# A change to a kernel

A Trainium2 kernel in raw Bass. Each change is traced through the code before it is run; then its result is given, and at the end why.

## The inputs

From the reference program:

~~~python
D_MODEL = 1024
BATCH = 1
SEQ = 256
DEPTH = 1
N_META = 16
CHUNK = 128
PAD_FRONT = CHUNK - N_META
D_MIX = D_MODEL
RET_HEADS = 4
RET_DK = D_MIX // 2 // RET_HEADS
RET_DV = D_MIX // 2 // RET_HEADS
MLSTM_HEADS = 4
MLSTM_DH = D_MIX // 2 // MLSTM_HEADS
CONV_K = 5
N_EXPERTS = 16
EC_CAPACITY = 2
D_FF = 128 * ((8 * D_MODEL // 3 + 127) // 128)
ROPE_BASE = 10000.0
EPS = 1e-6
NEG = -1e30
RET_QK = RET_HEADS * RET_DK
RET_V = RET_HEADS * RET_DV
ML_W = MLSTM_HEADS * MLSTM_DH
N_GATES = 4 * MLSTM_HEADS
PROJ_SIZES = (RET_QK, RET_QK, RET_V, RET_V, ML_W, ML_W, ML_W, ML_W, N_GATES)
PROJ_COLS = sum(PROJ_SIZES)
SPLIT_AT = tuple(int(s) for s in np.cumsum(PROJ_SIZES)[:-1])
DEPTH_2 = 2
N_EVEN = (DEPTH_2 + 1) // 2
N_ODD = DEPTH_2 // 2
NEG_INF = -1e30
Q_BLOCK = 128
FOX_WIDTH = D_MODEL // 2
FOX_HEAD_DIM = 64
FOX_HEADS = FOX_WIDTH // FOX_HEAD_DIM
SC_WIDTH = D_MODEL - FOX_WIDTH
SC_GROUPS = SC_WIDTH // 64
SC_K = 3
LRU_WIDTH = D_MODEL
LRU_BW = 256
RG_CONV_K = 4
def setup_inputs(seed=0):
    out = dict(first_inputs(seed))
    for name, value in second_inputs(seed + 1).items():
        if name != "x":
            out[name + "_2"] = value
    return out
def setup_inputs(seed=0):
    import zlib
    import numpy as np
    out = dict(_drawn_inputs(seed))
    spreads = {}
    factors = {'conv_b': 4.062,
     'g_mix_post_2': 2.719,
     'g_cross_pre_2': 3.533,
     'g_cross_post_2': 3.046,
     'g_ffn_pre_2': 2.792,
     'g_ffn_post_2': 4.259,
     'c_conv_b_2': 4.679,
     'c_b_a_2': 60.135,
     'c_b_i_2': 23.503}
    for name, (base, spread) in spreads.items():
        noise = np.random.default_rng([zlib.crc32(name.encode()), seed]).standard_normal(out[name].shape)
        drawn = base * np.exp(spread * noise) if base else spread * noise
        out[name] = jnp.asarray(drawn.astype(out[name].dtype))
    for name, factor in factors.items():
        out[name] = (out[name] * factor).astype(out[name].dtype)
    return out
~~~

## The kernel

This version passes the check below. Parts that the changes do not touch are left out, as marked.

~~~python
from contextlib import ExitStack
import numpy as np
import concourse.bass as bass
from concourse import mybir
P = 128
F32 = mybir.dt.float32
F32R = mybir.dt.float32r
U32 = mybir.dt.uint32
ALU = mybir.AluOpType
ACT = mybir.ActivationFunctionType
AX = mybir.AxisListType
D = 1024
KT = D // P
# ... lines 14 to 19 left out
EXP = 16
CAP = 2 * T // EXP
DFF = 2816
FT = DFF // P
# ... lines 24 to 27 left out
SLOTS = 11
# ... lines 29 to 31 left out
ESLOTS = 8
DOWN_END = [-(-DFF * (g + 1) // D) for g in range(ESLOTS)]
DOWN_SLOT = [(D * (j + 1) - 1) // DFF for j in range(FT)]
# ... lines 35 to 48 left out
        _at += _n
B_A_AT = P * VEC_AT["c_b_a_2"][0] + VEC_AT["c_b_a_2"][1]
LAM_AT = P * VEC_AT["c_lam_2"][0] + VEC_AT["c_lam_2"][1]
# ... lines 52 to 59 stand in the diff
    return 4 * sum(at < e or (at == e and (what == "gate" or stage == "down")) for at, what in KV_STAGES)
def constants():
    p = np.arange(P)[:, None]
    f = np.float32
    c = {}
    c["ident"] = np.eye(P, dtype=f)
# ... lines 66 to 95 left out
def build(nc, t, out):
    with ExitStack() as ctx:
# ... lines 98 to 103 left out
        def S(name):
            if name not in sems:
                sems[name] = ctx.enter_context(nc.semaphore(name))
            return sems[name]
        bank = [ctx.enter_context(nc.psum_tensor(f"bank{i}", [P, 512], F32)) for i in range(8)]
        W = sb("weight_ring", SLOTS * SLOT)
        ident = sb("ident", P)
        ones = sb("ones", P)
# ... lines 112 to 129 left out
        def z(cols, at=None):
            if at is None:
                at = cursor[0]
                cursor[0] += cols
            assert at + cols <= ARENA, (at, cols)
            return Z[:, at:at + cols]
        def tiles(ap, n):
            return ap.rearrange("p (t n) -> p t n", t=n)
# ... lines 138 to 216 left out
        aff = z(TT * EXP, 24896)
        u2 = z(KT * T, 19456)
# ... lines 219 to 229 stand in the diff
        rank = z(TT, 24576)
        o = 21808
# ... lines 232 to 280 left out
        for L in range(2):
# ... lines 282 to 285 left out
            for c in range(FT // 2):
                C_CHUNKS += [(f"gate{L}", c), (f"up{L}", c)]
# ... lines 288 to 299 stand in the diff
                self.taken = {"act": 0, "dve": 0}
                self.last = {}
# ... lines 302 to 325 left out
        for L in range(2):
# ... lines 327 to 332 left out
            in_projections([(name, L, c) for c in range(FT // 2) for name in ("gate", "up")], ["dve"] * FT, 2 + 3 * L)
# ... lines 334 to 339 left out
        for name, c in C_CHUNKS:
# ... lines 341 to 346 left out
            elif name == "c_gates":
                entry = C["c_gates", 7]
            elif name[:-1] in ("xq", "gate", "up"):
                entry = C[name[:-1], L, c]
            elif (name, c) in OUT_ENDS:
# ... lines 352 to 368 left out
        def chunk_landed(eng, k):
            s = k % CSLOTS
            eng.wait_ge(landed(s), 16 * (A_USES[s] + B_USES[s] + k // CSLOTS + 1))
# ... lines 372 to 377 left out
        def proj_ready(eng, k):
            eng.wait_ge(S("proj_ready"), k + 1)
        SMALL = {"vectors": 1, "pads": 3, "half_bias": 4, "lru_rate": 5, "lru_pads": 6}
        MIX_GATES, MIX_HEADS = KT + 1, KT + 1
        MEM_TOKENS = 64
        def vec_row_load(eng, tile, name, n):
            at = VEC_AT[name][1]
            src = t[name]
            letters = "abc"[:len(src.shape)]
            flat = src if len(src.shape) == 1 else src.rearrange(" ".join(letters) + " -> (" + " ".join(letters) + ")")
# ... lines 388 to 394 stand in the diff
        MLSTM_C = 0.25 * float(P) ** -0.5
        block = ctx.enter_context(nc.Block())
        @block.sync
        def _(sp):
            x, meta = t["x"][0], t["meta_tokens"]
            xt = tiles(xtok, TT)
            sp.dma_start(xt[META:P, 0, :], x[0:P - META, :]).then_inc(S("tokens_landed"), 16)
            sp.dma_start(xt[0:META, 0, :], meta).then_inc(S("tokens_landed"), 16)
# ... lines 403 to 408 left out
            for k, (name, c) in enumerate(A_CHUNKS):
# ... lines 410 to 412 left out
                sp.dma_start(tiles(raw_slot(k), KT), src[:, :, 256 * c:256 * c + 256]).then_inc(landed(k % CSLOTS), 16)
# ... lines 414 to 440 left out
            def expert_slot(s):
                return W[:, s * DFF:(s + 1) * DFF]
            mem = t["mem_2"][0].rearrange("(i p) n -> p i n", p=P)
            def last_a_use(s):
                lo, hi = s * DFF // CSLOT, ((s + 1) * DFF - 1) // CSLOT
                return max(max(k for k in range(NA) if k % CSLOTS == a) for a in range(lo, min(hi, CSLOTS - 1) + 1)) + 1
            def pair_slot(g):
                return W[:, 2 * g * DFF:2 * (g + 1) * DFF]
            def rows_of(name, e):
                return t[name][0][e:e + 1].rearrange("a (p t) n -> p (a t n)", p=P)
            def first_gate_load(s):
                sp.dma_start(expert_slot(s), rows_of("w_gate", 0)[:, s * DFF:(s + 1) * DFF]).then_inc(landed(s), 16)
            def pair_load(name, e, g):
                sp.dma_start(pair_slot(g), rows_of(name, e)[:, 2 * g * DFF:2 * (g + 1) * DFF]).then_inc(landed(g), 16)
# ... lines 455 to 458 left out
            def last_down_load():
                src = rows_of("w_down", EXP - 1)
                at = 2 * (PAIRS - 2) * DFF
                sp.dma_start(W[:, at:at + DFF], src[:, at:at + DFF]).then_inc(landed(PAIRS - 2), 16)
                sp.dma_start(W[:, at + DFF:at + 2 * DFF], src[:, at + DFF:at + 2 * DFF]).then_inc(landed(2 * (PAIRS - 2) + 1), 16)
                g = PAIRS - 1
                sp.wait_ge(S("up_used"), 8 * EXP)
                mid = (ESLOTS - 1) * DFF
                sp.dma_start(W[:, 2 * g * DFF:mid], src[:, 2 * g * DFF:mid]).then_inc(landed(g), 16)
                sp.dma_start(W[:, mid:LAST_ROWS], src[:, mid:LAST_ROWS]).then_inc(landed(ESLOTS - 1), 16)
                sp.dma_start(W[:, LAST_ROWS:FT * D], src[:, LAST_ROWS:FT * D]).then_inc(S("apart_landed"), 16)
            def next_kv_load(e, stage):
                blocks = kv_blocks_through(e, stage)
                if blocks % 8 == 0 and (e, stage) in KV_STAGES and blocks < KV_BLOCKS:
                    sp.wait_ge(S("kv_used"), blocks)
                    kv_load(blocks // 8)
            def rest_of_expert(e):
# ... lines 476 to 482 stand in the diff
                    if e == EXP - 1 and g == PAIRS - 2:
                        last_down_load()
                        break
                    pair_load("w_down", e, g)
            def ahead_load(slot):
                sp.dma_start(ahead[slot - AHEAD_SLOT], rows_of("w_up", 0)[:, slot * DFF:(slot + 1) * DFF])\
                  .then_inc(S("apart_landed"), 16)
            sp.wait_ge(S("proj_ready"), 2 * last_a_use(0))
# ... lines 491 to 503 stand in the diff
            sp.wait_ge(S("norm_sum"), 1)
            ahead_load(AHEAD_SLOT)
            for s in range(2):
# ... lines 507 to 521 stand in the diff
                    sp.wait_ge(S("down_used"), 8 * e - 8 + 2 * g + 2)
                    pair_load("w_gate", e, g)
                rest_of_expert(e)
            def chunk_source(name, c):
# ... lines 526 to 542 left out
                if name == "gate":
                    return gu_w[:, :, col]
                if name == "up":
                    return gu_w[:, :, DFF + 256 * c:DFF + 256 * c + 256]
# ... lines 547 to 556 left out
            for k, (name, c) in enumerate(C_CHUNKS):
                if k < CSLOTS:
                    g = min(g for g in range(ESLOTS) if DOWN_END[g] * D >= (k + 1) * CSLOT)
# ... lines 560 to 563 left out
                sp.dma_start(tiles(raw_slot(k), src.shape[1]), src).then_inc(landed(k % CSLOTS), 16)
# ... lines 565 to 586 left out
        def _(pool):
            pool.wait_ge(landed(0), 16)
# ... lines 589 to 601 left out
            for n in range(H * TT):
# ... lines 603 to 615 left out
                pool.tensor_tensor(blk, blk, ident[0:ROWS[i], 0:ROWS[i]], ALU.add).then_inc(S("pool_mixer"), 1)
# ... lines 617 to 630 left out
            pool.wait_ge(S("utok_ready"), 2 * TT)
            pool.memset(choice_tables, 0.0).then_inc(S("pool_steps"), 1)
            pool.wait_ge(S("pool_steps"), 1)
# ... lines 634 to 640 left out
            last.then_inc(S("pool_steps"), 1)
            for q in range(1, 4):
                pool.wait_ge(S("norm_squares"), KT + q + 1)
                pool.wait_ge(S("pool_steps"), q + 1)
                pool.tensor_tensor(mem_squares[:, 0:512], mem_squares[:, 0:512], mem_squares[:, 512 * q:512 * q + 512], ALU.add)\
                    .then_inc(S("pool_steps"), 1)
            pool.wait_ge(S("pool_steps"), 5)
            pool.tensor_tensor(mem_squares[:, 0:256], mem_squares[:, 0:256], mem_squares[:, 256:512], ALU.add).then_inc(S("pool_steps"), 1)
# ... lines 649 to 651 left out
        def _(pe):
# ... lines 653 to 656 left out
            for n in range(24):
                pe.matmul(bank[7][:, 0:P], ones[:], ones[:], start=True, stop=True)
            pe.wait_ge(S("tokens_landed"), 32)
            for n in range(10):
                pe.matmul(bank[7][:, 0:P], ones[:], ones[:], start=True, stop=True)
            def turn_x(i, j):
                return pe.transpose(bank[i][:, P * j:P * j + ROWS[j]], xnorm[0:ROWS[j], j, P * i:P * i + P],
                                    ident[0:ROWS[j], 0:ROWS[j]])
# ... lines 665 to 672 left out
            for j, n in enumerate(VEC_COUNT):
                last = pe.transpose(bank[7][:, T + P * j:T + P * j + n], vrow[0:n, P * j:P * j + P], ident[0:n, 0:n])
# ... lines 675 to 751 left out
            for n in range(2 * H):
                project_tile(16 + n)
                if n == 4:
                    pe.wait_ge(S("values_taken"), TT)
                    pe.wait_ge(S("gate_rows_ready"), 1)
                    for j in range(TT):
                        last = pe.transpose(bank[4][0:ROWS[j], 8 * j:8 * j + 8], Bb[0:8, P * j:P * j + ROWS[j]], ident[0:8, 0:8])
# ... lines 759 to 771 left out
            def scores(q, k, gate, sem):
                pe.wait_ge(*gate)
# ... lines 774 to 779 left out
            def head_sum(src, dst_bank, sem):
                pe.matmul(bank[dst_bank][:, 0:T], ones[:], src, start=True, stop=True).then_inc(S(sem), 1)
# ... lines 782 to 792 left out
            for n in range(8):
# ... lines 794 to 807 left out
                if d == 0:
                    pe.matmul(bank[3][:, 0:P], ones[:], pt[:, 0, 0:P], start=True, stop=True)
                    last = pe.matmul(bank[3][:, P:T], ones[:], key_sum[:, P:T], start=True, stop=True)
                else:
                    pe.matmul(bank[3][:, 0:P], ones[:], key_sum[:, 0:P], start=True, stop=True)
                    pe.matmul(bank[3][:, P:T], ones[:], pt[:, 2, P:T], start=True, stop=False)
                    last = pe.matmul(bank[3][:, P:2 * P], ones[:], pt[:, 1, P:2 * P], start=False, stop=True)
# ... lines 815 to 822 left out
            def ret_scores(h):
# ... lines 824 to 826 left out
                elif h == 1:
# ... lines 828 to 902 left out
            def rows_of_u(n):
                j, half = n // 2, n % 2
                b = UTOK_BANKS[n]
                for i in range(4):
                    last = pe.transpose(bank[b][0:ROWS[j], P * i:P * i + P], u23[:, 4 * half + i, P * j:P * j + ROWS[j]], ident[:])
                last.then_inc(S("utok_ready"), 1)
            def token_sums():
                for j in range(TT):
                    last = pe.matmul(bank[7][0:ROWS[j], j:j + 1], SQ[:, P * j:P * j + ROWS[j]], ones[:, 0:1],
# ... lines 912 to 923 left out
            token_sums().then_inc(S("norm_sum"), 1)
# ... lines 925 to 930 left out
            for n in range(2 * TT):
                if n == 4:
                    pe.wait_ge(S("aff_ready"), 1)
                    a3 = tiles(aff, TT)
                    for m in range(TT):
                        last = pe.transpose(bank[7][:, P * m:P * m + ROWS[m]], a3[0:ROWS[m], m, 0:1].to_broadcast([ROWS[m], P]),
                                            ident[0:ROWS[m], 0:ROWS[m]])
                    last.then_inc(S("affT_ready"), 1)
                    for m in range(TT):
# ... lines 940 to 958 stand in the diff
                last.then_inc(S("utok_ready"), 1)
            def choice_rows():
                pe.wait_ge(S("choice_steps"), 3)
                for at, src in ((EXP, picked), (0, running)):
                    for j in range(TT):
                        c = 288 + 2 * EXP * j + at
                        last = pe.transpose(bank[5][0:ROWS[j], c:c + EXP], src[0:EXP, P * j:P * j + ROWS[j]], ident[0:EXP, 0:EXP])
# ... lines 966 to 987 left out
            def kv_block(n):
                piece, values, c = n // 8, n // 4 % 2, n % 4
                m3 = tiles(mm[:, 2048 * (piece // 4):2048 * (piece // 4) + 2048], KT)
# ... lines 991 to 997 left out
                for a in range(2):
                    for i in range(2):
                        m = m3[:, 2 * (piece % 4) + i, :]
# ... lines 1001 to 1006 left out
            def rows_to_features():
                for i in range(4):
                    last = pe.transpose(bank[7][:, P * i:P * i + P], xs_tok[:, P * i:P * i + P], ident[:])
                last.then_inc(S("xs_ready"), 1)
            def hidden(e, first_bank, sem, use):
                for s in range(ESLOTS):
# ... lines 1013 to 1018 stand in the diff
                    w = W[:, s * DFF:(s + 1) * DFF]
                    if e == 0 and use == 1:
                        pe.wait_ge(landed(s), 16 * (A_USES[s] + 1))
                    elif e == 0 and s >= AHEAD_SLOT:
# ... lines 1023 to 1028 stand in the diff
                        pair_landed(pe, e, s // 2, use)
                    w = w.rearrange("p (f j) -> p f j", j=FT)
                    for c, (lo, hi) in enumerate(HCHUNKS):
                        for half in range(2):
                            last = pe.matmul(bank[first_bank + c][MPAD * half:MPAD * half + MPAD, 0:(hi - lo) * HF],
                                             xs3[:, s, :], w[:, lo:hi, HF * half:HF * half + HF],
                                             start=(s == 0), stop=(s == ESLOTS - 1), skip_group_check=True)
# ... lines 1036 to 1041 stand in the diff
                if t == 0:
                    pe.wait_ge(S("y_taken"), e)
                    pe.wait_ge(S("se_ready"), e)
                elif first_bank == 6:
# ... lines 1046 to 1050 left out
            def gather_first():
                pe.wait_ge(S("utok_taken"), 6)
# ... lines 1053 to 1056 left out
            for b in range(2):
                pe.wait_ge(S("rows_taken"), b + 1)
                if b == 1:
                    pe.wait_ge(S("choice_steps"), 1)
# ... lines 1061 to 1078 stand in the diff
                pe.wait_ge(S("hid_ready"), 3 * e + 3)
                for j in range(HF):
                    if j == 8 and e + 1 < EXP:
                        row_slots(e + 1)
                    last = pe.transpose(bank[j // 4][:, P * (j % 4):P * (j % 4) + P], hid3[:, :, j], ident[:])
                    if j % 4 == 3 or j == HF - 1:
# ... lines 1085 to 1091 stand in the diff
                for j in range(FT):
                    if j < HF and j % 4 == 0:
# ... lines 1094 to 1099 stand in the diff
                            pe.wait_ge(landed(DOWN_SLOT[j]), 32)
# ... lines 1101 to 1107 stand in the diff
                                         W[:, j * D + 512 * half:j * D + 512 * half + 512],
                                         start=(j == 0), stop=(j == FT - 1), skip_group_check=True)
                    if j + 1 in DOWN_END:
                        last.then_inc(S("down_used"), 1)
                    if j % 5 == 4 and kv_blocks(e, "down"):
                        if j == 4:
                            pe.wait_ge(S("xs_taken"), e + 3)
                        kv_block(kv_blocks(e, "down")[j // 5])
            for t in range(2):
                scatter(EXP, t, ACC[0] + 2 * t)
            for n in range(18):
                pe.matmul(bank[7][:, 0:P], ident[:], ident[:], start=True, stop=True)
            xh, xl = tiles(x_high, KT), tiles(x_low, KT)
            def to_features(j, t):
                for half in range(2):
                    pe.wait_ge(S("xn_ready"), 4 * j + 2 * t + half + 1)
                    for i in range(4):
                        at = D * t + 512 * half + P * i
                        last = pe.transpose(feature_bank(j, t, half)[:, P * i:P * i + P], YG[:, at:at + P], ident[:])
# ... lines 1127 to 1171 left out
            def turn(j, b, key):
                pe.wait_ge(S("turn_taken"), 2 * j - 2 + b + 1)
                dst = bank[pj.entries[C[key]][0]]
                for half in range(2):
                    for t in range(2):
                        at = 512 * b + 256 * t + P * half
                        last = pe.transpose(dst[:, 256 * half + P * t:256 * half + P * t + P], YG[:, at:at + P], ident[:])
# ... lines 1179 to 1185 left out
            def out_half(key, j, t, half, y, first=False, last=False, used=False, low_ready=None):
# ... lines 1187 to 1199 left out
                elif used:
# ... lines 1201 to 1238 left out
            def fox_transposes(n):
# ... lines 1240 to 1243 left out
                for b in range(3):
                    last = pe.transpose(bank[7][:, P * b:P * b + P], e[:, P * b:P * b + P], ident[:])
# ... lines 1246 to 1455 left out
        def _(act):
# ... lines 1457 to 1466 left out
            act.dma_start(ident[:], t["ident"]).then_inc(S("ident_landed"), 16)
# ... lines 1468 to 1474 left out
            def cast_a_to(end):
                while cast_a[0] < end:
                    k = cast_a[0]
                    act.wait_ge(landed(k % CSLOTS), 16 * (k // CSLOTS + 1))
                    act.activation(high_slot(k), raw_slot(k), ACT.Copy).then_inc(S("weights_high"), 1)
                    cast_a[0] += 1
            act.wait_ge(S("ones_ready"), 1)
            act.wait_ge(S("tokens_landed"), 32)
            xt = tiles(xtok, TT)
            def x_square(j):
                r = ROWS[j]
                after(act.activation(SQ[0:r, 0:D], xt[0:r, j, :], ACT.Square, scale=1.0 / 32, accum_out=stat[0:r, j:j + 1]))
# ... lines 1487 to 1498 left out
            for i in range(KT):
                act.wait_ge(S("xt_ready"), i + 1)
                act.wait_ge(S("small_ready"), SMALL["vectors"])
                act.activation(mix_high(i), bank[i][:, 0:T], ACT.Copy, scale=vec("mix_norm_g", i)).then_inc(S("mix_high"), 1)
# ... lines 1503 to 1505 left out
            act.activation(gw_high, gw_raw, ACT.Copy).then_inc(S("mix_high"), 1)
# ... lines 1507 to 1533 left out
            def take(k, dst, func=ACT.Copy, scale=1.0, src=None):
# ... lines 1535 to 1538 left out
            def values(dst, first, count):
                d3 = tiles(dst, TT)
                for j in range(TT):
# ... lines 1542 to 1544 left out
                    act.activation(d3[0:ROWS[j], j, :], bank[first + j][0:ROWS[j], :], ACT.Copy).then_inc(S("values_taken"), 1)
            act.wait_ge(S("small_ready"), SMALL["pads"])
            mv_T, mo_T, rq_T, rk_T, rv_T, rg_T = (tiles(x, H) for x in (mvT, moT, rqT, rkT, rvT, rgT))
            for k in range(24):
                if k < 8:
                    take(k, qkp[:, k, PAD:PAD + T])
                elif k < 12:
# ... lines 1552 to 1555 left out
                if 12 <= k < 16:
                    for i in range(2 * k - 24, 2 * k - 22):
                        act.wait_ge(S("xt_ready"), KT + i + 1)
                        act.activation(ht3[:, i, :], bank[6 + i % 2][:, 0:T], ACT.Copy).then_inc(S("stream_taken"), 1)
# ... lines 1560 to 1592 left out
            def hm_square(h):
                act.wait_ge(S("hn_centred"), h + 1)
                act.activation(head_square, hm3[:, h, :], ACT.Square).then_inc(S("hn_squares"), 1)
# ... lines 1596 to 1621 left out
            def ret_take(h):
                act.wait_ge(S("ret_ready"), h + 1)
                act.activation(ret3[:, h, :], bank[3][:, 0:T], ACT.Copy).then_inc(S("ret_taken"), 1)
            def ret_square(h):
                act.wait_ge(S("hn_centred"), H + h + 1)
                act.activation(tiles(ret_squares, H)[:, h, :], ret3[:, h, :], ACT.Square).then_inc(S("hn_squares"), 1)
# ... lines 1628 to 1636 left out
            def head_high(first):
                for n in range(first, first + H):
                    i = H + n if n < H else n - H
                    act.wait_ge(S("y_ready"), n + 1)
                    act.activation(mix_high(i), hm3[:, n, :] if n < H else u3[:, i, :], ACT.Copy).then_inc(S("mix_high"), 1)
# ... lines 1642 to 1661 left out
            for i in range(KT):
                act.wait_ge(S("proj_taken_dve"), i + 1)
                act.activation(SQ[:, T * i:T * i + T], ht3[:, i, :], ACT.Square).then_inc(S("norm_squares"), 1)
                act.activation(u23[:, i, :], ht3[:, i, :], ACT.Copy, scale=vec("ffn_norm_g", i)).then_inc(S("u_ready"), 1)
            act.wait_ge(S("norm_sum"), 1)
# ... lines 1667 to 1679 left out
            for n in range(2 * TT):
                j, half = n // 2, n % 2
                act.wait_ge(S("utok_ready"), n + 1)
# ... lines 1683 to 1692 stand in the diff
                act.wait_ge(S("rows_ready"), count)
                act.activation(xs_tok, bank[6][:], ACT.Copy).then_inc(S("rows_taken"), 1)
            def take_xs(count):
                act.wait_ge(S("xs_ready"), count)
                act.activation(xs.rearrange("p (h i s) -> p h i s", h=2, s=MPAD), bank[7][:].rearrange("p (i h s) -> p h i s", h=2, s=MPAD),
                               ACT.Copy).then_inc(S("xs_taken"), 1)
            act.wait_ge(S("rows_ready"), 1)
            for b in range(2):
                act.activation(xs_tok[:, 256 * b:256 * b + 256], bank[6][:, 256 * b:256 * b + 256], ACT.Copy).then_inc(S("rows_taken"), 1)
            x4 = xs.rearrange("p (h i s) -> p h i s", h=2, s=MPAD)
            for b in range(2):
# ... lines 1704 to 1718 stand in the diff
                    act.activation(th[:, HF * lo:HF * hi], bank[c][:, 0:HF * (hi - lo)], ACT.Tanh, scale=0.5)\
                       .then_inc(S("gate_tanh"), 1)
                log_exp_set()
# ... lines 1722 to 1727 stand in the diff
                if e + 1 < EXP:
                    take_rows(e + 2)
                for b in range(3):
# ... lines 1731 to 1734 left out
                    act.activation(hidT[:, 512 * b:512 * b + n], bank[b][:, 0:n], ACT.Copy).then_inc(S("hidT_taken"), 1)
# ... lines 1736 to 1738 left out
                act.activation(ys, bank[6][:], ACT.Copy).then_inc(S("y_taken"), 1)
# ... lines 1740 to 1742 left out
            def mean_square(j, t, half, src, at):
                s = stat[:, 8 * t + at:8 * t + at + 4]
                junk = SQ[:, 1024 + 512 * half:1536 + 512 * half]
                ins = act.activation(junk, src, ACT.Square, scale=1.0 / 32, accum_out=s[:, half:half + 1])
# ... lines 1747 to 1773 left out
            def take_features(j, t):
                for half in range(2):
                    act.wait_ge(S("feat_ready"), 4 * j + 2 * t + half + 1)
                    act.activation(tiles(x_high, KT)[:, 4 * half:4 * half + 4, P * t:P * t + P],
                                   tiles(feature_bank(j, t, half)[:], 4), ACT.Copy).then_inc(S("hi_ready"), 1)
# ... lines 1779 to 1793 left out
            def cast_weights_to(end):
                while casts[0] < len(split_chunks) and split_chunks[casts[0]] < end:
                    k = split_chunks[casts[0]]
                    chunk_landed(act, k)
                    act.activation(high_slot(k), raw_slot(k), ACT.Copy).then_inc(S("weights_high"), 1)
                    casts[0] += 1
            def take_turned(j, b):
                act.wait_ge(S("turn_ready"), 2 * j - 2 + b + 1)
                act.activation(YG[:, 512 * b:512 * b + 512], acc_bank(j, 0, b)[:], ACT.Copy).then_inc(S("turn_taken"), 1)
            def result_sum(t, half):
# ... lines 1804 to 1806 left out
                act.activation(SQ[:, 1024 + 512 * half:1536 + 512 * half], htok[:, at:at + 512], ACT.Square, scale=1.0 / 32,
# ... lines 1808 to 1811 left out
                else:
# ... lines 1813 to 1815 left out
                    after(act.activation(s[:, 4:5], s[:, 5:6], ACT.Copy, scale=-0.5))
            def both_rates(t):
                s = stat[:, 8 * t:8 * t + 8]
                act.wait_ge(S("x_ready"), 2 * t + 1)
                if t:
                    for half, at in ((0, 2), (1, 7)):
                        act.wait_ge(S("x_ready"), 2 * t + half + 1)
                        ins = act.activation(SQ[:, 1024 + 512 * half:1536 + 512 * half], x2[:, D + 512 * half:D + 512 * half + 512],
                                             ACT.Square, scale=1.0 / 32, accum_out=s[:, at:at + 1])
# ... lines 1825 to 1853 left out
            def conv_high(t):
                act.wait_ge(S("mixed_out"), t // 2 + 1)
                act.activation(y_high[:, 1024 + 256 * t:1536 + 256 * t], fc[:, 256 * t:256 * t + 512], ACT.Copy)\
                   .then_inc(S("value_high"), 1)
            def take_fox_probs(n):
                act.wait_ge(S("pt_ready"), n + 1)
                act.activation(fox_pt[n % 2], bank[7][:, 0:384], ACT.Copy).then_inc(S("pt_taken"), 1)
            fox_softmax(0)
            fox_softmax(1)
            for n in range(8):
# ... lines 1864 to 1871 left out
                if n % 2 == 1:
                    act.wait_ge(S("att_out"), n + 1)
                    tile = n // 2
                    act.activation(y_high[:, 256 * tile:256 * tile + 256], bank[4][:, 0:256], ACT.Copy)\
# ... lines 1876 to 1878 left out
                elif n:
# ... lines 1880 to 1882 left out
            def cross_attention(L):
# ... lines 1884 to 1891 left out
                def take_probs(h):
                    act.wait_ge(S("pt_ready"), n0 + h + 1)
                    act.activation(att_pt[(n0 + h) % 2], bank[6][:], ACT.Copy).then_inc(S("pt_taken"), 1)
                def take_values(h):
                    act.wait_ge(S("att_out"), n0 + h + 1)
                    act.activation(y_high[:, 512 * h:512 * h + 512], bank[7][:], ACT.Copy).then_inc(S("mixed_high"), 1)
# ... lines 1898 to 1925 left out
            def ffn(L):
# ... lines 1927 to 1933 left out
                for k in range(FT // 2):
# ... lines 1935 to 1941 left out
                    act.activation(hidden_high(k), fth[k % 2], ACT.Copy).then_inc(S("value_high"), 1)
# ... lines 1943 to 1971 left out
            def gelu_in(k):
# ... lines 1973 to 1977 left out
                act.activation(lgate[:, 512 * k:512 * k + 512], b[:], ACT.Copy).then_inc(S("proj_taken_act"), 1)
# ... lines 1979 to 1982 left out
            def gelu_high(k):
                act.wait_ge(S("mixed_out"), 2 + k + 1)
                act.activation(y_high[:, 512 * k:512 * k + 512], SQ[:, 512 * k:512 * k + 512], ACT.Copy).then_inc(S("mixed_high"), 1)
# ... lines 1986 to 2031 left out
        def _(dve):
# ... lines 2033 to 2042 left out
            dve.memset(ones[:], 1.0).then_inc(S("ones_ready"), 1)
# ... lines 2044 to 2283 left out
            after(dve.tensor_tensor(logit_rows, ident[:, 0:EXP], ident[:, 32:32 + EXP], ALU.add))
            after(dve.tensor_tensor(logit_rows, logit_rows, ident[:, 64:64 + EXP], ALU.add))
            dve.tensor_tensor(logit_rows, logit_rows, ident[:, 112:112 + EXP], ALU.add)
# ... lines 2287 to 2296 left out
            for i in range(KT):
# ... lines 2298 to 2303 left out
                if i:
                    dve.wait_ge(S("norm_squares"), i + 1)
# ... lines 2306 to 2330 left out
            dve.wait_ge(S("tokens_landed"), MEM_TOKENS)
            row, used = bank[7][:, 0:T], 0
            for j in range(TT):
                r, lo = ROWS[j], P * j
                parts = [(2, ALU.is_equal, lo, lo + r, before[0:r, 0:r]), (1, ALU.is_gt, lo, T, ones[0:r, 0:1].to_broadcast([r, T - lo]))]
                if j:
                    parts.append((0, ALU.is_ge, 0, lo, ones[0:r, 0:1].to_broadcast([r, lo])))
# ... lines 2338 to 2345 left out
            dve.wait_ge(S("pool_steps"), 1)
# ... lines 2347 to 2370 left out
            dve.wait_ge(S("choice_steps"), 4)
            def pick_rows(e):
# ... lines 2373 to 2379 stand in the diff
                    rows = htok[:, 512 * n:512 * n + 512]
                    dve.tensor_tensor(rows, rows, bank[6 + n % 2][:], ALU.add).then_inc(S("scatter_taken"), 1)
# ... lines 2382 to 2390 left out
            for e in range(EXP):
                for n in kv_blocks(e, "gate"):
# ... lines 2393 to 2405 left out
                dve.wait_ge(S("up_used"), 8 * e + 8)
                dve.wait_ge(S("gu_ready"), 3 * e + 3)
                for c, (lo, hi) in enumerate(HCHUNKS):
# ... lines 2409 to 2415 stand in the diff
                        normed = tiles(mm[:, 2048 * L:2048 * L + 2048], KT)
                        for i in range(KT):
                            dve.scalar_tensor_tensor(out=normed[:, i, :], in0=m_T[:, i, :], scalar=mem_gains[:, 8 * L + i:8 * L + i + 1],
                                                     in1=RSTD[:, 0:256], op0=ALU.mult, op1=ALU.mult).then_inc(S("norm_out"), 1)
                for n in kv_blocks(e, "down"):
# ... lines 2421 to 2781 left out
~~~

## The check

Each version is built for the chip and then run in the instruction-level simulator with its race detector on. The run must end, and the outputs must be finite and agree with the reference within bounds. A version can fail by a data race, a semaphore race, a deadlock, NaN or inf, wrong values, a read of memory that it has not written, or a refusal by the build. The simulator fills memory that was never written with NaN and refuses most reads of bytes that still belong to an earlier tile.

## Change 1, to the kernel above

~~~diff
--- before.py
+++ after.py
@@ -52,8 +52,8 @@
 VEC_COUNT = [sum(n for _, n in rows) for rows in VEC_ROWS]
 KV_PIECES = 8
 KV_BLOCKS = 8 * KV_PIECES
-KV_STAGES = [(1, "gate"), (2, "gate"), (3, "gate"), (4, "gate"), (5, "gate"), (5, "down"), (6, "down"), (7, "gate"),
-             (8, "gate"), (8, "down"), (9, "down"), (10, "gate"), (11, "gate"), (12, "gate"), (13, "gate"), (14, "gate")]
+KV_STAGES = [(2, "gate"), (3, "gate"), (4, "gate"), (5, "gate"), (5, "down"), (6, "down"), (7, "gate"),
+             (8, "gate"), (8, "down"), (9, "down"), (10, "gate"), (11, "gate"), (11, "down"), (12, "gate"), (13, "gate"), (14, "gate")]
 def kv_blocks(e, stage):
     return range(4 * KV_STAGES.index((e, stage)), 4 * KV_STAGES.index((e, stage)) + 4) if (e, stage) in KV_STAGES else range(0)
 def kv_blocks_through(e, stage):
@@ -219,11 +219,12 @@
         rate_cols = stat[:, 6:9]
         SLOT_COLS = slice(384, 386)
         PAIRS = ESLOTS // 2
-        AHEAD_SLOT = ESLOTS // 2
-        ahead = [z(DFF, at) for at in (0, 2816, 7680, 13280)]
-        mem_squares = z(KT * 256, 10496)
-        memtok = z(2 * D, 10496)
-        mT = z(KT * 256, 5632)
+        AHEAD_SLOT = ESLOTS - 5
+        ahead = [z(DFF, at) for at in (0, 2816, 10496, 7680, 13312)]
+        late_up = z(DFF, 0)
+        memtok = z(2 * D, 5632)
+        mT = z(KT * 256, 2816)
+        mem_squares = z(KT * 256, 12288)
         before = z(P, 23344)
         compared = z(1088, 23472)
         tallies = z(3 * TT, 24560)
@@ -288,12 +289,12 @@
             C_CHUNKS += [(f"down{L}", c) for c in range(FT // 2)]
         c_index = {key: k for k, key in enumerate(C_CHUNKS)}
         A_USES = [len([k for k in range(NA) if k % CSLOTS == s]) for s in range(SLOTS)]
-        B_USES = [(3 * EXP - (s >= PAIRS - 2) if s < PAIRS else 1) if s < ESLOTS else 0 for s in range(SLOTS)]
+        B_USES = [(3 * EXP - (s == PAIRS - 2) if s < PAIRS else 1) if s < ESLOTS else 0 for s in range(SLOTS)]
         LAST_ROWS = (FT - 1) * D
         def landed(s):
             return S(f"ring_landed{s}")
         def pair_landed(eng, e, g, use):
-            eng.wait_ge(landed(g), 16 * (A_USES[g] + 3 * e + use - (g >= PAIRS - 2)))
+            eng.wait_ge(landed(g), 16 * (A_USES[g] + 3 * e + use - (g == PAIRS - 2)))
         class Projections:
             def __init__(self):
                 self.entries = []
@@ -388,7 +389,7 @@
             eng.dma_start(vrow[at:at + n, tile * P:(tile + 1) * P], flat.rearrange("(r f) -> r f", f=P))\
                .then_inc(S("vec_landed"), 16)
         UTOK_BANKS = [0, 1, 2, 3, 6, 4]
-        STREAM_BANKS = [4, 0, 1, 2]
+        STREAM_BANKS = [0, 1, 2, 3]
         key_sum = rows[0]
         def unit_sum_ready(n):
             return H * TT + 2 * n + 2
@@ -476,7 +477,10 @@
                 next_kv_load(e - 1, "down")
                 for g in range(PAIRS):
                     sp.wait_ge(S("gate_used"), 8 * e + 2 * g + 2)
-                    pair_load("w_up", e, g)
+                    if e == 1 and g == PAIRS - 1:
+                        sp.dma_start(expert_slot(2 * g), rows_of("w_up", e)[:, 2 * g * DFF:(2 * g + 1) * DFF]).then_inc(landed(g), 16)
+                    else:
+                        pair_load("w_up", e, g)
                 next_kv_load(e, "gate")
                 for g in range(PAIRS):
                     sp.wait_ge(S("up_used"), 8 * e + 2 * g + 2)
@@ -491,13 +495,14 @@
             first_gate_load(0)
             sp.wait_ge(S("hm_ready"), H)
             sp.wait_ge(S("r_scores"), H)
-            ahead_load(AHEAD_SLOT + 2)
+            ahead_load(AHEAD_SLOT + 3)
             sp.wait_ge(S("ret_ready"), H)
             sp.dma_start(before, t["before"]).then_inc(S("tokens_landed"), 16)
-            ahead_load(AHEAD_SLOT + 3)
+            ahead_load(AHEAD_SLOT + 4)
             sp.wait_ge(S("y_ready"), 2 * H)
             sp.dma_start(tiles(memtok, 2), mem).then_inc(S("tokens_landed"), 16)
             ahead_load(AHEAD_SLOT + 1)
+            ahead_load(AHEAD_SLOT + 2)
             for s in range(1, ESLOTS):
                 sp.wait_ge(S("proj_ready"), 2 * last_a_use(s))
                 first_gate_load(s)
@@ -507,15 +512,19 @@
                 sp.wait_ge(S("gate_used"), s + 1)
                 sp.dma_start(expert_slot(s), rows_of("w_up", 0)[:, s * DFF:(s + 1) * DFF])\
                   .then_inc(S("half_landed") if s else landed(0), 16)
+            sp.wait_ge(S("gate_used"), 3)
+            sp.dma_start(expert_slot(2), rows_of("w_up", 0)[:, 2 * DFF:3 * DFF]).then_inc(landed(1), 16)
             sp.wait_ge(S("gate_used"), 4)
-            pair_load("w_up", 0, 1)
+            sp.dma_start(expert_slot(3), rows_of("w_down", 0)[:, 3 * DFF:4 * DFF]).then_inc(landed(3), 16)
             for g in range(PAIRS - 2, PAIRS):
                 sp.wait_ge(S("gate_used"), 2 * g + 2)
                 pair_load("w_down", 0, g)
-            for g in range(PAIRS - 2):
-                sp.wait_ge(S("up_used"), 2 * g + 2)
-                pair_load("w_down", 0, g)
+            sp.wait_ge(S("up_used"), 2)
+            pair_load("w_down", 0, 0)
+            sp.wait_ge(S("up_used"), 3)
+            sp.dma_start(expert_slot(2), rows_of("w_down", 0)[:, 2 * DFF:3 * DFF]).then_inc(landed(1), 16)
             sp.wait_ge(S("up_used"), ESLOTS)
+            sp.dma_start(late_up, rows_of("w_up", 1)[:, (ESLOTS - 1) * DFF:ESLOTS * DFF]).then_inc(S("apart_landed"), 16)
             kv_load(0)
             for e in range(1, EXP):
                 for g in range(PAIRS):
@@ -940,19 +949,20 @@
                         last = pe.transpose(bank[5][0:EXP, P * m:P * m + ROWS[m]], a3[0:ROWS[m], m, :], ident[0:ROWS[m], 0:ROWS[m]])
                     last.then_inc(S("affT_ready"), 1)
                 rows_of_u(n)
-            pe.wait_ge(S("tokens_landed"), MEM_TOKENS)
             m3 = memtok.rearrange("p (j f t) -> p j t f", j=2, t=KT)
-            for b in range(4):
-                pe.wait_ge(S("utok_taken"), b + 1)
+            def memory_features(b):
+                if b == 0:
+                    pe.wait_ge(S("tokens_landed"), MEM_TOKENS)
+                else:
+                    pe.wait_ge(S("utok_taken"), 10 + b)
                 for i in range(2):
                     for j in range(2):
-                        last = pe.transpose(bank[b][:, 256 * i + P * j:256 * i + P * j + P],
-                                            m3[:, j, 2 * b + i, :], ident[:])
+                        last = pe.transpose(bank[7][:, 256 * i + P * j:256 * i + P * j + P], m3[:, j, 2 * b + i, :], ident[:])
                 last.then_inc(S("utok_ready"), 1)
             ht3 = tiles(hT[:], KT)
             for n in range(4):
                 t, half = n // 2, n % 2
-                pe.wait_ge(S("utok_taken"), 6 + n)
+                pe.wait_ge(S("utok_taken"), n + 1)
                 for i in range(4):
                     at = META + P * t
                     last = pe.transpose(bank[STREAM_BANKS[n]][:, P * i:P * i + P], ht3[:, 4 * half + i, at:at + P], ident[:])
@@ -1013,6 +1023,8 @@
                     if use == 2 and s % 4 == 1 and e:
                         if s == 1:
                             pe.wait_ge(S("kv_taken"), kv_blocks_through(e, "gate"))
+                            if e == 1:
+                                pe.wait_ge(S("utok_taken"), 14)
                         scatter(e, s // 4)
                     if use == 1 and s == 2 and e == 0:
                         pe.wait_ge(S("xs_taken"), 2)
@@ -1023,6 +1035,9 @@
                         if s == AHEAD_SLOT:
                             pe.wait_ge(S("apart_landed"), 16 * (ESLOTS - AHEAD_SLOT))
                         w = ahead[s - AHEAD_SLOT]
+                    elif e == 1 and use == 2 and s == ESLOTS - 1:
+                        pe.wait_ge(S("apart_landed"), 16 * (ESLOTS - AHEAD_SLOT + 1))
+                        w = late_up
                     elif e == 0 and s == 1:
                         pe.wait_ge(S("half_landed"), 16)
                     elif s % 2 == 0:
@@ -1036,6 +1051,8 @@
                     last.then_inc(S(sem), 1)
                     if e == 0 and use == 1 and s == 4:
                         choice_rows()
+                    if e == 1 and use == 1 and s % 2 == 0:
+                        memory_features(s // 2)
                     if use == 1 and s % 2 == 0 and kv_blocks(e, "gate"):
                         kv_block(kv_blocks(e, "gate")[s // 2])
             def scatter(e, t, first_bank=6):
@@ -1061,18 +1078,20 @@
                 for i in range(2):
                     last = pe.transpose(bank[7 - 2 * b][:, P * i:P * i + P], xs_tok[:, P * (2 * b + i):P * (2 * b + i) + P], ident[:])
                 last.then_inc(S("xs_ready"), 1)
-            pe.wait_ge(S("utok_taken"), 14)
+            pe.wait_ge(S("utok_taken"), 10)
             hid3 = th.rearrange("p (f j) -> p f j", j=HF)
             for e in range(EXP):
                 pe.wait_ge(S("xs_taken"), e + 2 if e else 1)
                 hidden(e, 0, "gate_used", 1)
                 if e == 0:
-                    pe.wait_ge(S("pool_steps"), 6)
+                    pe.wait_ge(S("pool_steps"), 2)
                     row_slots(0)
-                    pe.matmul(bank[7][:, 0:256], ones[:], mem_squares[:, 0:256], start=True, stop=True).then_inc(S("norm_sum"), 1)
                     pe.wait_ge(S("choice_steps"), 4)
                 hidden(e, 3, "up_used", 2)
                 pe.wait_ge(S("scatter_taken"), 4 * e)
+                if e == 1:
+                    pe.wait_ge(S("pool_steps"), 6)
+                    pe.matmul(bank[7][:, 0:256], ones[:], mem_squares[:, 0:256], start=True, stop=True).then_inc(S("norm_sum"), 1)
                 if e + 1 < EXP:
                     pe.wait_ge(S("ste_ready"), TT * (e + 2))
                     gather()
@@ -1085,7 +1104,7 @@
                         last.then_inc(S("hidT_ready"), 1)
                 if e + 1 < EXP:
                     pe.wait_ge(S("rows_taken"), e + 3)
-                    if e == 0:
+                    if e == 1:
                         pe.wait_ge(S("norm_rstd"), 1)
                     rows_to_features()
                 pairs = 0
@@ -1094,6 +1113,8 @@
                         pe.wait_ge(S("hidT_taken"), 3 * e + j // 4 + 1)
                     while pairs <= DOWN_SLOT[j] // 2:
                         pair_landed(pe, e, pairs, 3)
+                        if e == 0 and pairs == 1:
+                            pair_landed(pe, 0, PAIRS - 1, 3)
                         pairs += 1
                     if e == EXP - 1:
                         if DOWN_SLOT[j] == 2 * (PAIRS - 2) + 1:
@@ -1101,7 +1122,7 @@
                         if DOWN_SLOT[j] == ESLOTS - 1:
                             pe.wait_ge(landed(ESLOTS - 1), 32)
                         if j == FT - 1:
-                            pe.wait_ge(S("apart_landed"), 16 * (ESLOTS - AHEAD_SLOT + 1))
+                            pe.wait_ge(S("apart_landed"), 16 * (ESLOTS - AHEAD_SLOT + 2))
                     at = P * (j % HF) + MPAD * (j // HF)
                     for half in range(2):
                         last = pe.matmul(bank[6][MPAD * half:MPAD * half + MPAD, :], hidT[:, at:at + MPAD],
@@ -1683,10 +1704,7 @@
                 act.activation(tiles(ut3[0:ROWS[j], j, :], KT)[:, :, MPAD * half:MPAD * half + MPAD],
                                bank[UTOK_BANKS[n]][0:ROWS[j], :].rearrange("p (m t) -> p t m", t=KT), ACT.Copy,
                                scale=rate_cols[0:ROWS[j], j:j + 1]).then_inc(S("utok_taken"), 1)
-            for b in range(4):
-                act.wait_ge(S("utok_ready"), 6 + b + 1)
-                act.activation(mT[:, 512 * b:512 * b + 512], bank[b][:], ACT.Copy).then_inc(S("utok_taken"), 1)
-            act.wait_ge(S("utok_ready"), 14)
+            act.wait_ge(S("utok_ready"), 10)
             for n in range(4):
                 act.activation(htok[:, 512 * n:512 * n + 512], bank[STREAM_BANKS[n]][:], ACT.Copy).then_inc(S("utok_taken"), 1)
             def take_rows(count):
@@ -1704,15 +1722,21 @@
                 act.wait_ge(S("xs_ready"), b + 1)
                 act.activation(x4[:, :, 2 * b:2 * b + 2, :], bank[7 - 2 * b][:, 0:256].rearrange("p (i h s) -> p h i s", h=2, s=MPAD),
                                ACT.Copy).then_inc(S("xs_taken"), 1)
-            act.wait_ge(S("utok_taken"), 10)
-            m_T, m_sq = tiles(mT, KT), tiles(mem_squares, KT)
-            for q in range(4):
-                act.activation(m_sq[:, 2 * q:2 * q + 2, :], m_T[:, 2 * q:2 * q + 2, :], ACT.Square).then_inc(S("norm_squares"), 1)
+            def memory_taken():
+                for b in range(4):
+                    act.wait_ge(S("utok_ready"), 10 + b + 1)
+                    act.activation(mT[:, 512 * b:512 * b + 512], bank[7][:], ACT.Copy).then_inc(S("utok_taken"), 1)
+                act.wait_ge(S("utok_taken"), 14)
+                m_T, m_sq = tiles(mT, KT), tiles(mem_squares, KT)
+                for q in range(4):
+                    act.activation(m_sq[:, 2 * q:2 * q + 2, :], m_T[:, 2 * q:2 * q + 2, :], ACT.Square).then_inc(S("norm_squares"), 1)
             def take_slots(e):
                 if e:
                     act.wait_ge(S("se_ready"), e)
                 act.activation(chosen, bank[2 if e else 6][:, SLOT_COLS], ACT.Copy).then_inc(S("slots_taken"), 1)
             for e in range(EXP):
+                if e == 1:
+                    memory_taken()
                 exp_tanh_set()
                 act.wait_ge(S("gate_used"), 8 * e + 8)
                 for c, (lo, hi) in enumerate(HCHUNKS):
@@ -1722,6 +1746,7 @@
                 if e == 0:
                     act.wait_ge(S("hidT_ready"), 1)
                     take_slots(0)
+                if e == 1:
                     act.wait_ge(S("norm_sum"), 2)
                     after(act.activation(RSTD[:, 0:256], bank[7][:, 0:256], ACT.Ln, bias=eps, scale=1.0 / D))
                     act.activation(RSTD[:, 0:256], RSTD[:, 0:256], ACT.Exp, scale=-0.5).then_inc(S("norm_rstd"), 1)
@@ -2373,7 +2398,7 @@
                 for j in range(TT):
                     dve.tensor_scalar(ste3[:, j, 0:CAP], iota_row[:, 1:CAP + 1], c3[:, j, e:e + 1], c3[:, j, EXP + e:EXP + e + 1],
                                       ALU.is_equal, ALU.mult).then_inc(S("ste_ready"), 1)
-            dve.wait_ge(S("utok_taken"), 14)
+            dve.wait_ge(S("utok_taken"), 10)
             def scatter_add(e):
                 for n in range(4):
                     dve.wait_ge(S("scatter_ready"), 4 * e - 4 + n + 1)
@@ -2409,7 +2434,7 @@
                     v = th[:, HF * lo:HF * hi]
                     dve.scalar_tensor_tensor(out=v, in0=v, scalar=0.5, in1=bank[3 + c][:, 0:HF * (hi - lo)], op0=ALU.mult, op1=ALU.mult)\
                        .then_inc(S("hid_ready"), 1)
-                if e == 0:
+                if e == 1:
                     dve.wait_ge(S("norm_rstd"), 1)
                     m_T = tiles(mT, KT)
                     for L in range(2):
~~~

### Trace

1. Hunks in order.
   - KV_STAGES drops (1,gate) and adds (11,down).
   - AHEAD_SLOT goes 4→3. `ahead` has five tiles, and late_up, memtok, mT and mem_squares are placed anew.
   - B_USES and pair_landed subtract one only for g=2.
   - STREAM_BANKS becomes [0,1,2,3].
   - SP: expert 1's up pair 3 is halved, the ahead loads are renumbered, the expert 0 up/down loads are split, and late_up is loaded.
   - PE: memory transposes move to expert 1 on bank 7. The stream waits, late_up operand, square sum, landed(3) wait and apart_landed total change.
   - ACT: memory_taken and the Ln/Exp step move to e=1. DVE: waits for utok_taken 10 and normalises at e=1.

2. KV stages. There are still 16 entries, so 64 blocks. Odd indices end a piece: (3,g), (5,g), (6,d), (8,g), (9,d), (11,g), (12,g), (14,g). Does a piece get loaded before its first use? (6,d) is serviced by `next_kv_load(e - 1, "down")` in expert 7, before that expert's up loads; (11,g) is serviced before the down loads of expert 11; (12,g) is serviced before expert 13. Each wait is on blocks already issued by PE. No cycle.

3. Arena ranges, in columns: ahead slot 3 [0,2816), slot 4 [2816,5632), slot 5 [10496,13312), slot 6 [7680,10496), slot 7 [13312,16128). memtok is [5632,7680), mT [2816,4864), mem_squares [12288,14336), late_up [0,2816). The five ahead tiles and memtok are disjoint. mT covers slot 4, and mem_squares covers slots 5 and 7. Is that ordered? ACT writes mT only after utok_ready 11, which PE raises inside expert 1's gate, after all of expert 0's up matmuls. The squares follow on ACT. late_up is issued after `sp.wait_ge(S("up_used"), ESLOTS)`, so slot 3's reader is done.

4. Earlier tenants. New early DMA bytes are [5632,7680) and [12544,13312) after y_ready 2H, and [16096,16128) after ret_ready. The allocations in lines 232 to 280 are left out, as are kv_load's buffer and mm. Those overlaps cannot be decided here and remain the residual risk.

5. landed counts in expert 0, beyond A_USES.
   - landed(0): gate, up slot 0, down pair 0 = 3.
   - landed(1): gate, up slot 2, down slot 2 = 3.
   - landed(2): gate and down pair 2 = 2.
   - landed(3): gate, down slot 3, down pair 3 = 3.

   pair_landed's subtraction for g==2 alone matches. Down of slot 1 comes with pair 0, since a pair is slots 0 and 1. B_USES for slot 3 is then 3·16 = 48: three per expert. In expert 15, landed(3) gets gate, up and the slice up to mid, also three. Matches.

6. Can two loads in flight on landed(3) satisfy a wait wrongly? The gate wait for slot 3 is A+1, and `sp.wait_ge(S("gate_used"), 4)` delays the next increment until it has passed. PE's later waits in expert 0 ask for A+3, which needs both down loads complete. The first stands at pairs==1, before slot 3 is read. Down slot 2's load waits up_used 3, after PE's A+2 wait on landed(1). No mixed increments.

7. Ring overwrites. Slot 3's down is written after gate use 4; its up operand comes from ahead[0]. Slot 2's up is written after gate_used 3 and its down after up_used 3. Slots 0 and 1 get down after up_used 2. Each write follows its reader.

8. apart_landed: five ahead loads = 80, awaited at s==3. late_up makes 96; expert 1, s==7 waits 16·6 = 96. The last down slice makes 112; the final wait is 16·(5+2) = 112. late_up cannot be issued before the 80 wait has passed, because it needs up_used 8. SP loads only W slot 6 for expert 1's up pair 3, and the late_up branch precedes the pair branch, so W slot 7 is never read as up weights there.

9. Stream turn. UTOK_BANKS puts blocks 0 to 3 in banks 0 to 3. The nth stream write waits utok_taken n+1, which frees bank n. utok_ready reaches 10, ACT waits 10 and raises utok_taken to 10; PE and DVE wait 10. hidden(0) may then write banks 0 to 2. Bank 4 was block 5, freed at utok_taken 6, which gather_first awaits.

10. Bank 7 in expert 1. PE waits xs_taken 3: two first halves plus rows_to_features of expert 0. Thus ACT has read bank 7 before memory_features(0). The mem DMA is covered by tokens_landed 64 (two token loads, before, mem). b=1,2,3 wait utok_taken 11,12,13, matching ACT's copies. Does scatter reuse the bank too early? At use 2, s==1, `pe.wait_ge(S("utok_taken"), 14)` stands before it. No kv block runs in expert 1 now, so there is no second user in its gate phase.

11. Could ACT and PE block each other there? ACT finishes expert 0 (including y_taken and xs_taken) before memory_taken. PE's four batches need only ACT's preceding copies. ACT then goes to gate_used 16, which PE reaches. No cycle.

12. Square sum. ACT waits its own utok_taken 14 and squares four pieces, norm_squares KT+1 to KT+4. Pool's steps run 3, 4, 5, 6, and PE waits 6. At e=0 PE now asks for pool_steps 2, the `last.then_inc` that precedes the folds; lines 634 to 640 are left out, but the following `wait pool_steps q + 1` with q=1 confirms the count is 2. The matmul to bank 7 follows scatter_taken 4, so DVE has read both scatter banks.

13. Ln on ACT waits norm_sum 2: token sums gave 1, this gives 2. The matmul needs DVE's scatter adds and Pool, neither of which waits for norm_rstd at that point. ACT raises norm_rstd; PE waits for it at e==1 before rows_to_features writes bank 7. DVE's normalisation at e==1 waits norm_rstd after its hid_ready work, so PE's hid_ready wait is not behind it. The removed e=0 PE wait protected only the removed bank 7 read.

14. normed is first read by kv blocks in expert 2, after DVE's e=1 pass; PE's wait for norm_out would be in lines left out. mT is still intact then: no printed load targets [2816,4864) in expert 1. New operands are legal: transposes and ones-matmul into PSUM, Pool only in SBUF.

15. Forecast: all printed counts, banks and overwrites close. The riskiest new access is ACT's copy from bank 7 to mT over an old ahead tile while scatter wants the bank; it is closed by `pe.wait_ge(S("utok_taken"), 14)` and by utok_ready 11 coming after expert 0. The remaining doubt is an unseen arena tenant, which would show as a data race. A pass is expected.

Verdict before the run: it passes the check (chance of passing: 73 in 100).

### Result

The version passed the check. It also gave the right result on a Trainium2 chip.

## Why change 1 passed

A near version failed with a data race:

~~~text
PsumBankConflict: PSUM bank conflict (core 0): PE WRITE(bank7) and the earlier Activation READ(bank7) both use PSUM bank 7, partitions 0-31, and nothing orders them: the earlier instruction is Activation instruction #269 and engine PE is only synchronized with Activation instructions through #268.
Prior Instruction I-11646 : ACT Activation wait:S[utok_ready]>=14 out=[dt.float32@arena_set+4352:[[25096, 128], [1, 512]]] in=[dt.float32@bank7_set:[[512, 128], [1, 512]], 0, 1, 0] func=ActivationFunctionType.Copy  update:S[utok_taken]++1
[cut]
~~~

From that version to this one:

~~~diff
--- before.py
+++ after.py
@@ -1024,4 +1024,6 @@
                         if s == 1:
                             pe.wait_ge(S("kv_taken"), kv_blocks_through(e, "gate"))
+                            if e == 1:
+                                pe.wait_ge(S("utok_taken"), 14)
                         scatter(e, s // 4)
                     if use == 1 and s == 2 and e == 0:
~~~

Change 1 moves the memory transposes into expert 1's gate phase and sends all four batches through one bank, `bank[7]`. The PSUM page of the Trainium skill gives the rule: two engines must not touch one PSUM bank and quadrant without an order between them.

Within the batches, `pe.wait_ge(S("utok_taken"), 10 + b)` asks for 11, 12 and 13, so each batch waits for Activation's copy of the one before. Nothing in that loop covers the fourth copy, which raises `utok_taken` to 14. The next PE write to bank 7 is `scatter(e, s // 4)` in expert 1's up phase. The added `pe.wait_ge(S("utok_taken"), 14)` at s == 1 orders it after that copy.

The near version lacks exactly these two lines. Its message names a PE write to bank7 against an Activation read that waits `utok_ready` >= 14, the fourth copy. PE is ordered only through Activation instruction #268, and the read is #269. That fits a last wait of 13. The message is cut before any PE instruction is shown; the scatter is likely. In the earlier kernel the copies used banks 0 to 3, and PE waited for `utok_taken` 14 before `hidden` began. The version after change 1 also gave the right result on the chip; the near version on a chip is not run.

The trace in hindsight. Step 10 decided it: it asked whether scatter reuses bank 7 too early, and closed this with the wait for 14, the very line the near version lacks. The recount agrees: `utok_taken` goes 10 to 14, the batch waits are 11, 12, 13, `apart_landed` goes 80, 96, 112, and landed(1) and landed(3) each gain three in expert 0, landed(2) two. Step 4 left open the arena tenants in left-out lines and step 14 the `norm_out` wait; the pass settles both for this program. Step 12 took the count 2 from the following wait, because the lines before `last.then_inc` are left out.

To carry over. When several PSUM copies are moved onto one bank, check the last copy as well as those between batches: another engine's next write to that bank and quadrant, even in another routine, needs an order after the last copy, such as a wait for the final count.
